# A change to a kernel

A Trainium2 kernel in raw Bass. Each change is traced through the code before it is run; then its result is given, and at the end why.

## The inputs

From the reference program:

~~~python
D_MODEL = 1024
BATCH = 1
SEQ = 512
DEPTH = 1
DEC_BATCH = 8
DEC_SEQ = 8
PAST_LEN = 1024
PAGE_SIZE = 128
HEAD_DIM = 64
MIX_WIDTH = D_MODEL
GROUP_WIDTH = MIX_WIDTH // 4
N_GROUP_HEADS = GROUP_WIDTH // HEAD_DIM
H_RWKV = N_GROUP_HEADS
H_FOX = N_GROUP_HEADS
H_MOBA = N_GROUP_HEADS
H_SB = N_GROUP_HEADS
H_ATT = H_FOX + H_MOBA + H_SB
RWKV_DECAY_RANK = 64
RWKV_A_RANK = 64
RWKV_GATE_RANK = 128
N_RWKV_COLS = 3 * GROUP_WIDTH + RWKV_DECAY_RANK + RWKV_A_RANK + RWKV_GATE_RANK
N_IN = N_RWKV_COLS + 3 * H_ATT * HEAD_DIM + H_FOX
D_FF = 4 * D_MODEL
MOBA_BLOCK = 256
MOBA_TOPK = 3
Q_BLOCK = 128
MOBA_Q_BLOCK = 64
RMS_EPS = 1e-6
RWKV_GN_EPS = 64e-5
RWKV_DECAY_OFFSET = 0.5
FORGET_BIAS = 3.0
POOL_NUM = 5
POOL_DEN = 4
kernel_name = 'hybrid_rwkv7_fox_moba_stickbreaking_step'
~~~

The reference program's inputs, by name, type and shape:

~~~text
x_prompt: float32 [1, 512, 1024]
x_sample: float32 [8, 8, 1024]
cache_kv: float32 [1, 80, 128, 2, 12, 64]
cache_logf: float32 [1, 80, 128, 4]
state_wkv: float32 [1, 8, 4, 64, 64]
state_shift: float32 [1, 8, 1024]
page_table: int32 [8, 8]
attn_norm: float32 [1, 1024]
w_in: float32 [1, 1024, 3332]
rwkv_mu: float32 [1, 1024]
rwkv_w0: float32 [1, 256]
rwkv_w_up: float32 [1, 64, 256]
rwkv_a0: float32 [1, 256]
rwkv_a_up: float32 [1, 64, 256]
rwkv_g_up: float32 [1, 128, 256]
rwkv_k_k: float32 [1, 256]
rwkv_k_a: float32 [1, 256]
rwkv_r_k: float32 [1, 4, 64]
rwkv_gn_w: float32 [1, 256]
rwkv_gn_b: float32 [1, 256]
q_norm: float32 [1, 8, 64]
k_norm: float32 [1, 8, 64]
b_forget: float32 [1, 4]
w_out: float32 [1, 1024, 1024]
mlp_norm: float32 [1, 1024]
w_mlp_up: float32 [1, 1024, 4096]
w_mlp_down: float32 [1, 4096, 1024]
~~~

## The kernel

This version passes the check below. Parts that the changes do not touch are left out, as marked.

~~~python
from contextlib import ExitStack
import numpy as np
import concourse.bass as bass
from concourse import mybir
F32 = mybir.dt.float32
I32 = mybir.dt.int32
F32R = mybir.dt.float32r
ALU = mybir.AluOpType
ACT = mybir.ActivationFunctionType
AX = mybir.AxisListType
D = 1024
SEQ, DB, DT = 512, 8, 8
# ... lines 13 to 88 left out
def build(nc, d, o):
    ctx = ExitStack()
    with ctx:
# ... lines 92 to 116 left out
        Wraw = sb("Wraw", [128, 2, 2048])
# ... lines 118 to 232 left out
        S21 = rc[:, 864:864 + 1024]
        S4 = us[:, 8:16, :].rearrange("p a t -> p (a t)")
# ... lines 235 to 352 left out
        s_sum = sem("s_sum")
        s_hi = sem("s_hi")
        s_lo = sem("s_lo")
# ... lines 356 to 375 left out
        in_raw = [sem(f"in_raw{i}") for i in range(2)]
# ... lines 377 to 421 left out
        NR = 4
        N_T = 4
        mlp = []
        for r in range(NR):
# ... lines 426 to 440 left out
        def quad_of(q):
            return 4 * (q // 8 - 1) + q % 8 if q >= 8 and q % 8 < 4 else None
# ... lines 443 to 465 left out
        def raw_block(q, i, j):
            return mlp_place(Wraw, q)[:, 4 * j:4 * j + 4, i * 128:(i + 1) * 128]
        def raw_pair(i, p):
            q = 8 * (i // 4 + 1) + i % 4
            if p == 1:
                return S21.rearrange("p (f k c) -> p f k c", f=2, k=4)
# ... lines 472 to 475 left out
        def token_order(r, n):
            return (4, 0, 1, 2, 3) if (r, n) != (NR - 1, 1) else (0, 1, 2, 3, 4)
# ... lines 478 to 526 left out
        def turned_at(u):
            return 6 if u < APART else 4
        def is_sb(u):
            return 0 <= u < NU and UNITS[u][1] >= 4
        NA, NG = NU + 2, 4
        NB_G = DB // NG_B
        V_OUT = NB_G * (NPG + 2) - 5
        MIX_AT = ((), (), (0,), (1, 2, 3), (4, 5))
        NU_K = NPG * 3
        NJ = NPG + 1
        L_AT = (2, 6, 10)
        AFTER = {n: [("L", L_AT.index(n))] for n in L_AT}
        ORDER = []
        for n in range(A_FROM):
            ORDER += [("R", n)] + AFTER.get(n, [])
        PLAN = """
            As0 R23 R24 R25 Ap0 Ay0 As1 R26 R27 Ap1 R28 R29 Ay1 As2 R30 R31 R32 R33 R34 R35 R36 R37 R38 Ap2 Ay2 R39
            R40 As3 R41 R42 Ap3 R43 R44 Ay3 R45 R46 As4 R47 R48 Ap4 R49 Ay4 As5 R50 R51 R52 R53 R54 R55 R56 R57 Ap5
            R58 R59 R60 R61 R62 R63 R64 Ay5 As6 R65 Ap6 Ay6 As7 B0 R66 Ap7 R67 R68 B1 Ay7 R69 R70 As8 R71 R72 Ap8
            Ay8 As9 R73 R74 G0 G1 Ap9 G2 K0 G3 K1 G4 Ay9 K2 As10 K3 Ap10 Ay10 K4 As11 K5 Ap11 K6 Ay11 K7 As12 K8
            Ap12 K9 K10 K11 Ay12 K12 K13 As13 K14 Ap13 K15 Ay13 As14 K16 K17 K18 Ap14 K19 Ay14 K20 K21 K22 As15 K23
            N0 S0 Ap15 Ay15 P0 M0 X0 As16 K24 Ap16 K25 K26 Q0 K27 Ay16 X1 K28 K29 As17 K30 Ap17 Ay17 K31 As18 X2 K32
            K33 Ap18 K34 Ay18 K35 K36 As19 V0 K37 K38 V1 Ap19 K39 Ay19 K40 As20 K41 V2 V3 Ap20 Ay20 K42 As21 V4 K43
            Ap21 K44 V5 Ay21 K45 K46 As22 V6 K47 N1 Ap22 V7 Ay22 S1 As23 V8 Ap23 V9 Ay23 P1 As24 Ap24 F0 O0 T0 M1 X3
            Ay24 As25 Q1 Ap25 O1 X4 X5 Ay25 O2 V10 O3 V11 V12 V13 V14 V15 V16 V17 V18 V19 F1 T1
        """
        KINDS = [t.rstrip("0123456789") for t in PLAN.split()]
        ORDER += [(kind, int(t[len(kind):])) for kind, t in zip(KINDS, PLAN.split())]
        PAGES = [(ORDER.index(("K", 3 * s)), "K", s) for s in range(NB_G * NPG)]
        PAGES += [(ORDER.index(("V", g * (NJ + 1) + p + 1)), "V", g * NPG + p) for g in range(NB_G) for p in range(NPG)]
        PAGES = [(kind, s) for at, kind, s in sorted(PAGES)]
        SPARE = {("V", NPG + 4): 4, ("V", NPG + 5): 5, ("V", NPG + 6): 6}
        RING = [x for x in PAGES if x not in SPARE]
        def page_slot(kind, s):
            return SPARE[kind, s] if (kind, s) in SPARE else RING.index((kind, s)) % 4
        def page_home(kind, s):
            return ring4[page_slot(kind, s)]
        def page_wait(eng, kind, s):
            at = page_slot(kind, s)
            same = [x for x in PAGES[:PAGES.index((kind, s)) + 1] if page_slot(*x) == at]
            eng.wait_ge(in_page[at], 64 * len(same))
        def load_pages(eng, kind, s):
            at = page_slot(kind, s)
            g, p = divmod(s, NPG)
            homes = [page_at(eng, (NG_B * g + bb) * NPG + p) for bb in range(NG_B)]
            if at == 4:
                eng.wait_ge(spt_ps, NJ)
            elif at > 4:
                eng.wait_ge(s_ps, NU)
                eng.wait_ge(zn_ps, 2)
            elif RING.index((kind, s)) >= 4:
                was, before = RING[RING.index((kind, s)) - 4]
                if was == "K":
                    eng.wait_ge(kt_ps, 6 * (before + 1))
                else:
                    eng.wait_ge(spv_ps, NJ * (before // NPG) + before % NPG + 1)
            for bb in range(NG_B):
                src = d["cache_kv"][0, homes[bb], :, int(kind == "V"), :, :]
                eng.dma_start(ring4[at][:, bb, :], src.rearrange("n t h c -> (n t) (h c)")).then_inc(in_page[at], 64 // NG_B)
        def load_forgets(eng, first, landed):
            for n in range(first, DB * NPG, 2):
                b, p = divmod(n, NPG)
                eng.dma_start(Call[4 * b:4 * b + 4, p * PAGE:(p + 1) * PAGE],
                              d["logf_t"][page_at(eng, n), :, :].rearrange("n h t -> (n h) t")).then_inc(landed, 16)
        def unit_of(u):
            s, x = divmod(u, 3)
            g, p = divmod(s, NPG)
            return s, g, p, x
        block = ctx.enter_context(nc.Block())
        @block.sync
        def _(sp):
            for i, (t0, nr) in enumerate(TILES):
                sp.dma_start(xin[0:nr, i, :], xrows(i)).then_inc(in_x[i], 16)
                if i == 0:
                    sp.dma_start(cst[:, :], d["cst"]).then_inc(in_cst, 16)
                    sp.dma_start(prm[:, :], d["prm"]).then_inc(in_prm, 16)
            def load_piece(i):
                if i >= 2:
                    sp.wait_ge(*piece_used(i - 2))
                c0, cols = P_COLS[i]
                sp.dma_start(piece_raw(i), w_in[:, :, c0:c0 + cols]).then_inc(in_w[i % 2], 16)
            def load_mlp(q):
                if q >= 4 and quad_of(q - 2) is not None:
                    sp.wait_ge(s_lo, N_T + 4 * quad_of(q - 2) + 3)
                elif q >= 4:
                    sp.wait_ge(w_hi, split_at(q - 2))
                    sp.wait_ge(w_lo, split_at(q - 2))
                    r, i = divmod(q - 2, 8)
                    if i >= 4:
                        n, g = divmod(i - 4, 2)
                        sp.wait_ge(*((y_ps, 10 * r + 5 * n + 1) if g else (dn_used, 4 * r + 2 * n + 1)))
                landed = in_up[q] if q < 2 else in_raw[q % 2]
                sp.dma_start(mlp_place(Wraw, q), mlp[q]).then_inc(landed, 16)
            for n in range(3):
                cols = slice(n * 128, (n + 1) * 128)
                sp.dma_start(piece_raw(0)[:, :, cols], w_in[:, :, cols]).then_inc(in_wp[n], 16)
            load_piece(1)
            sp.dma_start(rc[:, 0:RC_KEPT], d["rc"][:, 0:RC_KEPT]).then_inc(in_rc, 16)
            sp.dma_start(small[:, 128:192], d["shift0"]).then_inc(in_const, 16)
            sp.dma_start(pt_sb[:, :], d["page_table"].rearrange("(o b) n -> o (b n)", o=1)).then_inc(in_const, 16)
            sp.wait_ge(xT_ps, 5)
            sp.dma_start(lora[:, 0:256], d["lora_wa"]).then_inc(in_lora, 16)
            sp.dma_start(lora[:, 256:512], d["rwkv_g_up"][0]).then_inc(in_lora, 16)
            sp.dma_start(knorm, d["k_norm"].rearrange("l h d -> l (h d)").to_broadcast([128, 512])).then_inc(in_kn, 16)
            for i in range(2, 9):
                load_piece(i)
            sp.wait_ge(qkv_ps, 30)
            sp.dma_start(rc[:, RC_KEPT:], d["rc"][:, RC_KEPT:]).then_inc(in_rc, 16)
            sp.dma_start(Wf[:, prompt_c:prompt_c + N_PC], d["pcst"]).then_inc(in_pc, 16)
            sp.dma_start(X4[:, 0:1024], d["s0"]).then_inc(in_s0, 16)
            sp.wait_ge(cT_ready, 1)
            sp.dma_start(sums_out, cT).then_inc(cT_out, 16)
            sp.wait_ge(cT_out, 16)
            for h in range(4):
                sp.dma_start(cb[:, h, :], sums_out[h:h + 1, :].to_broadcast([128, SEQ])).then_inc(in_cb, 16)
            sp.wait_ge(in_const, 16 * 2)
            load_forgets(sp, 0, in_lf)
            sp.wait_ge(c_ps, AT["U", 1] + 1)
            load_pages(sp, "K", 0)
            sp.wait_ge(masked_ready, 2)
            sp.dma_start(rc[:, 0:N_SC], d["sc"]).then_inc(in_sc, 16)
            sp.wait_ge(c_ps, AT["SS", 1] + 1)
            load_pages(sp, "K", 1)
            sp.wait_ge(rw_done, 1)
            for kind, s in PAGES[2:-1]:
                load_pages(sp, kind, s)
            sp.wait_ge(pv_ps, NU)
            sp.dma_start(four(out_raw[1]), w_out_piece(1)).then_inc(in_wo[1], 16)
            load_pages(sp, *PAGES[-1])
            sp.wait_ge(spt_ps, NB_G * NJ)
            for i in range(2, 4):
                sp.dma_start(four(out_raw[i]), w_out_piece(i)).then_inc(in_wo[i], 16)
            sp.wait_ge(stored, 16 * 12)
            sp.wait_ge(yt_ps, NB_G)
            for t in OUT_TILES:
                sp.dma_start(x2[0:TILES[t][1], t, :], xrows(t)).then_inc(in_resid, 16)
            for q in range(2):
                load_mlp(q)
            sp.wait_ge(o_ps, 10)
            for q in range(2, NM):
                load_mlp(q)
            for i, (t0, nr) in enumerate(TILES):
                sp.wait_ge(y_ready, 10 * NR - 4 + i)
                sp.dma_start(orows("y", i, 0, D), x2[0:nr, i, :]).then_inc(y_stored, 16)
            sp.wait_ge(y_stored, 16 * 5)
            sp.wait_ge(stored, 16 * (5 + 5 + 2))
            sp.wait_ge(k_out, 16 * 5)
            sp.wait_ge(k_out1, 16 * 5)
            sp.wait_ge(shift_out, 16 * 2)
        @block.gpsimd
        def _(pool):
            pool.wait_ge(shift_ev, 1)
            pool.dma_start(o["shift_prompt"], shift_sb[0:1, :]).then_inc(shift_out, 16)
            pool.dma_start(o["shift_sample"], shift_sb[1:9, :]).then_inc(shift_out, 16)
            for g in (2, 3):
                pool.wait_ge(qk_normed, 5 * (g + 1))
                for i, (t0, nr) in enumerate(TILES):
                    c0 = (g - 2) * QC
                    pool.dma_start(orows("kv", i, c0, c0 + QC), ring[0:nr, g % 2, i, :]).then_inc((k_out, k_out1)[g - 2], 16)
            pool.wait_ge(qkv_ps, 30)
            pool.wait_ge(in_const, 16 * 2)
            load_forgets(pool, 1, in_lfp)
            pool.wait_ge(qkv_ev, 30)
            for i, (t0, nr) in enumerate(TILES):
                pool.dma_start(orows("kv", i, AW, 2 * AW).rearrange("n (h c) -> n h c", h=2),
                               ring[0:nr, :, i, :]).then_inc(stored, 16)
            pool.wait_ge(logf_ready, 1)
            for i, (t0, nr) in enumerate(TILES):
                pool.dma_start(orows("logf", i, 0, 4), logf[0:nr, 4 * i:4 * i + 4]).then_inc(stored, 16)
            pool.wait_ge(rw_done, 1)
            pool.dma_start(o["wkv_prompt"], X4[:, 3648:3776]).then_inc(stored, 16)
            pool.dma_start(o["wkv_sample"], X4[:, 0:1024]).then_inc(stored, 16)
# ... lines 699 to 704 stand in the diff
            pe.wait_ge(in_cst, 16)
            def turn_row(i):
                t0, nr = TILES[i]
                pe.wait_ge(xs_ready, i + 1)
                if i >= 2:
                    pe.wait_ge(h_f, i - 1)
                base = (i % 2) * 1024
                for k in range(KT):
                    last = turn(PS[:, base + k * 128:base + k * 128 + nr], xs[0:nr, i, k * 128:(k + 1) * 128],
                                ident[0:nr, 0:nr])
                last.then_inc(xT_ps, 1)
            for i in range(4):
                turn_row(i)
            def mm3(out, lhs, rhs, start, stop, skip=False):
                (lH, lL), (rH, rL) = lhs, rhs
                mm(out, lH, rH, start=start, stop=False, skip_group_check=skip)
                mm(out, lH, rL, start=False, stop=False, skip_group_check=skip)
                return mm(out, lL, rH, start=False, stop=stop, skip_group_check=skip)
            def normed(k, t):
                return HR[:, k, t], hL[k // 6][:, k % 6, t]
            def tile(g, t):
                n, i = N_AT[g, t], g + 3
                t0, nr = TILES[t]
                if n >= 4:
                    pe.wait_ge(qkv_ev, n - 3)
                if n == 2:
                    pe.wait_ge(p_ready, 8)
                bank = (n % 4) * 512
                if t == 4:
                    piece_wait(pe, i)
                elif t == 0:
                    pe.wait_ge(g_hi, 3 + i)
                    pe.wait_ge(g_lo, 3 + i)
                for k in range(KT):
                    if t < 4:
                        last = mm3(PS[:, bank:bank + QW[g]], normed(k, slice(t0, t0 + nr)),
                                   (piece_hi(i)[:, k, :], piece_lo(i)[:, k, :]), k == 0, k == KT - 1)
                        continue
                    for rows, c0, c1 in ((slice(0, NS), 0, QH), (slice(64, 64 + NS), QH, QW[g])):
                        last = mm(PS[rows, bank:bank + c1 - c0], hs[k // 6][:, k % 6, :], piece_raw(i)[:, k, c0:c1],
                                  start=(k == 0), stop=(k == KT - 1), skip_group_check=True)
                last.then_inc(qkv_ps, 1)
            def mixed_half(m, a):
                i, c = m // 3, slice((m % 3) * 128, (m % 3 + 1) * 128)
                if m < 3 or m % 3 == 0:
                    pe.wait_ge(g_hi, m + 1 if m < 3 else 3 + i)
                    pe.wait_ge(g_lo, m + 1 if m < 3 else 3 + i)
                if m >= 3:
                    pe.wait_ge(p_ready, m - 2)
                out = pair((m + 1) % 3 + 1)
                for k in range(KT):
                    last = mm3(out[:, a, :], (piece_hi(i)[:, k, c], piece_lo(i)[:, k, c]),
                               normed(k, slice(a * 288, (a + 1) * 288)), k == 0, k == KT - 1)
                return last
            pe.wait_ge(hT_ready, 3)
            mixed_half(0, 0)
            turn_row(4)
            mixed_half(1, 0)
            pe.wait_ge(hT_ready, 5)
            mixed_half(0, 1).then_inc(p_ps, 1)
            mixed_half(1, 1).then_inc(p_ps, 1)
            for m in range(2, 8):
                if m == 7:
                    tile(0, 4)
                mixed_half(m, 0)
                mixed_half(m, 1).then_inc(p_ps, 1)
            def turn_qk(g, tiles):
                for t in tiles:
                    t0, nr = TILES[t]
                    r = g * 5 + t
                    pe.wait_ge(qk_normed, r + 1)
                    if r >= 4:
                        pe.wait_ge(tr_ev, r - 3)
                    base = (4 + r % 4) * 512
                    for j in range(3):
                        last = turn(PS[:, base + j * 128:base + j * 128 + nr],
                                    ring[0:nr, g % 2, t, j * 128:(j + 1) * 128], ident[0:nr, 0:nr])
                    last.then_inc(tr_ps, 1)
            def head_sums(j0, slot_n):
                for a in range(2):
# ... lines 785 to 1223 left out
            def quad(i):
# ... lines 1225 to 1236 left out
                def forms(p):
                    pe.wait_ge(s_hi, N_T + 4 * i + p + 1)
                    pe.wait_ge(s_lo, N_T + 4 * i + p + 1)
# ... lines 1240 to 1248 left out
                if i == 0:
                    pe.wait_ge(s_lo, N_T)
# ... lines 1251 to 1305 left out
            for r in range(1, NR):
# ... lines 1307 to 1310 left out
        def _(act):
            steps = [0]
            def link(ins):
                steps[0] += 1
                ins.then_inc(a_step, 1)
                act.wait_ge(a_step, steps[0])
# ... lines 1317 to 1547 left out
                    act.wait_ge(spv_ps, NJ + 7)
                f(h2H[:, j, 0:SEQ], mixT[:, j, 0:SEQ], ACT.Copy).then_inc(mix_hi, 1)
            for what, i in ORDER:
                if what == "V" and i >= V_OUT:
                    if i == V_OUT:
                        act.wait_ge(zn_ev, 2)
                        split_out(1)
                    for n in MIX_AT[i - V_OUT]:
                        split_mix(n)
                if (what, i) == ("T", NB_G - 1):
                    split_mix(6)
                    split_mix(7)
                if what == "As":
                    if 1 <= i <= NU and not is_sb(i - 1):
                        weigh(i - 1)
                elif what == "Ap":
                    if i >= 2:
                        take_p(i - 2)
                    if is_sb(i):
                        soften(i)
                    if is_sb(i - 1):
                        weigh(i - 1)
                elif what == "R":
                    take_product(i)
                elif (what, i) == ("G", 0):
                    evacuated(act, len(STEPS))
                    f(slot(3), slot(3), ACT.Exp, scale=-0.5).then_inc(gnstd_ready, 1)
                elif what == "K":
                    take_keys(i)
                elif what == "P":
                    softplus(i)
                elif what == "X":
                    if i % 3 < 2:
                        soft_exp(i // 3, i % 3)
                    else:
                        stick_exp(i // 3)
                elif what == "F":
                    take_result(i)
                elif what == "T":
                    place_result(i)
            def split_hi(q):
                if q >= 4:
                    act.wait_ge(*buffer_used(q))
                if q < 2:
                    act.wait_ge(in_up[q], 16)
                else:
                    act.wait_ge(in_raw[q % 2], 16 * (q // 2))
                f(mlp_place(WH, q), mlp_place(Wraw, q), ACT.Copy).then_inc(w_hi, 1)
            split_out(2)
            split_out(3)
            def square_rows(p):
                i = OUT_TILES[p]
                t0, nr = TILES[i]
                act.wait_ge(o_ev, o_taken(p))
                f(xs[0:nr, i, :], x2[0:nr, i, :], ACT.Square, accum_out=ssq[0:nr, i:i + 1]).then_inc(x2_ssq, 1)
                act.wait_ge(x2_ssq, p + 1)
                f(rstd[:, i:i + 1], ssq[:, i:i + 1], ACT.Sqrt, scale=1.0 / D, bias=eps).then_inc(x2_std, 1)
            def split_h2(p):
                t0, nr = TILES[OUT_TILES[p]]
                act.wait_ge(h2_f, p + 1)
                f(h2H[:, :, t0:t0 + nr], h2f[:, p % 2, :, 0:nr], ACT.Copy).then_inc(h2_hi, 1)
            split_hi(0)
            square_rows(0)
            split_hi(1)
            square_rows(1)
            for p in range(2, 4):
                split_h2(p - 2)
                square_rows(p)
            split_h2(2)
            split_h2(3)
            square_rows(4)
            split_h2(4)
            def square_u(row, r, u, us_row):
                f(u, r, ACT.Square)
                f(us_row, r[:, SEQ:T], ACT.Square)
                f(u_high(row), r, ACT.Square).then_inc(u_hi, 1)
            def form_hi(i, p):
                r, j = i // 4 + 1, i % 4
                q = 8 * r + j
                act.wait_ge(*pair_free(i, p))
# ... lines 1628 to 1634 stand in the diff
                    ins = f(form_pair(WH, p), raw_pair(i, p), ACT.Copy)
                ins.then_inc(s_hi, 1)
            def copy_p1(i):
                act.wait_ge(g_ps, 7 * i + 1)
                if i:
                    act.wait_ge(c_sum, 4 * (i - 1) + 1)
                f(P1c, PS[:, quad_bank(i, 0) * 512:quad_bank(i, 0) * 512 + 288], ACT.Copy).then_inc(x_copied, 1)
            def relu_last(i):
                act.wait_ge(c_sum, 4 * i + 3)
                link(f(relu[:, 0, 288:T], relu[:, 0, 288:T], ACT.Relu))
            def relu_first(i):
                act.wait_ge(g_ps, 7 * i + 5)
                f(relu[:, 1, 0:288], PS[:, quad_bank(i, 0) * 512:quad_bank(i, 0) * 512 + 288], ACT.Relu).then_inc(x_copied, 1)
            def relu_crossed(i):
                act.wait_ge(c_sum, 4 * i + 4)
                link(f(crossed, crossed, ACT.Relu))
                act.wait_ge(x_copied, 2 * i + 2)
            def square_quad(i, odd):
                r, j = i // 4 + 1, i % 4
                f0 = 2 * j + odd
                act.wait_ge(u_lo, 8 * r + 2 * j)
                if j == 0:
                    act.wait_ge(y_ps, 10 * r)
                square_u(f0, relu[:, 1 - odd, :], uf[:, 1 - odd, :], us[:, f0, :])
            for n in range(8):
                act.wait_ge(u_ps, n + 1)
                f(halves(relu[:, n % 2, :]), pair(n % 4), ACT.Relu).then_inc(u_relu, 1)
                act.wait_ge(u_relu, n + 1)
                if n >= 2:
                    act.wait_ge(u_lo, n - 1)
                square_u(n, relu[:, n % 2, :], uf[:, n % 2, :], us[:, n, :])
                if n % 2:
                    split_hi(n // 2 + 2)
                if n >= 4:
                    act.wait_ge(s_sum, n - 3)
                    src = t_block(Tf, (6, 5, 6, 7)[n - 4])
                    f(t_block(TF, n - 4), src, ACT.Copy).then_inc(s_hi, 1)
            split_hi(6)
            split_hi(7)
            form_hi(0, 0)
            form_hi(0, 1)
            for r in range(1, NR):
                for j in range(4):
                    i = 4 * (r - 1) + j
                    if j == 0:
                        form_hi(i, 2)
                    form_hi(i, 3)
                    if j:
                        relu_crossed(i - 1)
                        square_quad(i - 1, 1)
                    copy_p1(i)
                    if j:
                        square_quad(i - 1, 0)
                    if j < 3:
                        form_hi(i + 1, 0)
                        form_hi(i + 1, 1)
                    else:
                        split_hi(8 * r + 4)
                    relu_last(i)
                    relu_first(i)
                    if j < 3:
                        form_hi(i + 1, 2)
                relu_crossed(i)
                square_quad(i, 1)
                square_quad(i, 0)
                for at in range(5, 8):
                    split_hi(8 * r + at)
                if r < NR - 1:
                    form_hi(i + 1, 0)
                    form_hi(i + 1, 1)
        @block.vector
        def _(dve):
            steps = [0]
            def link(ins):
                steps[0] += 1
                ins.then_inc(v_step, 1)
                dve.wait_ge(v_step, steps[0])
            tt, ts, stt = nc.vector.tensor_tensor, nc.vector.tensor_scalar, nc.vector.scalar_tensor_tensor
            copy, red, recip = nc.vector.tensor_copy, nc.vector.tensor_reduce, nc.vector.reciprocal
            ttr = nc.vector.tensor_tensor_reduce
            MUL, ADD, SUB, MAX, MIN = ALU.mult, ALU.add, ALU.subtract, ALU.max, ALU.min
# ... lines 1716 to 1736 left out
            def rows_low(i):
                t0, nr = TILES[i]
                dve.wait_ge(h_hi, i + 1)
                for n, k in enumerate((slice(0, 6), slice(6, 8))):
                    ins = tt(hL[n][:, :, t0:t0 + nr], hf[:, i % 2, k, 0:nr], HR[:, k, t0:t0 + nr].bitcast(F32), SUB)
                ins.then_inc(hT_ready, 1)
            def piece_low(i):
# ... lines 1744 to 1746 left out
                tt(piece_lo(i), piece_raw(i), piece_hi(i).bitcast(F32), SUB).then_inc(g_lo, 1)
            def first_low(n):
                dve.wait_ge(g_hi, n + 1)
                c = slice(n * 128, (n + 1) * 128)
                tt(piece_lo(0)[:, :, c], piece_raw(0)[:, :, c], piece_hi(0)[:, :, c].bitcast(F32), SUB).then_inc(g_lo, 1)
# ... lines 1752 to 1772 left out
            def mix(m):
# ... lines 1774 to 1776 left out
                tt(x[:, 1:SEQ], p[:, 0:SEQ - 1], p[:, 1:SEQ], SUB).then_inc(v_step, 1)
                ts(x[:, 0:1], p[:, 0:1], -1.0, None, MUL).then_inc(v_step, 1)
                tt(xs4[:, :, 1:DT], ps4[:, :, 0:DT - 1], ps4[:, :, 1:DT], SUB).then_inc(v_step, 1)
                tt(xs4[:, :, 0:1], shift0[:, m, :].unsqueeze(2), ps4[:, :, 0:1], SUB).then_inc(v_step, 1)
# ... lines 1781 to 1881 left out
            link(tt(slot(1), slot(0), slot(8), SUB))
            for a in range(2):
                for s, n, w in ((slot(0)[:, a, 0:SEQ], 8, CH), (slot(0)[:, a, SEQ:T], 8, DT)):
# ... lines 1885 to 1887 left out
                    ins = tt(y, x[:, :, w - 1:w].to_broadcast([128, n, w]), x, SUB)
# ... lines 1889 to 1953 left out
            def rwkv_steps():
                for kind, dst, m in (("LT", 0, R_SU), ("L", 2, None), ("ArbT", 11, R_IU), ("LkT", 7, R_SU), ("ArkT", 12, R_IU)):
                    for a in range(2):
                        src = take(kind, a)
                        if kind == "L":
                            dve.wait_ge(in_rc, 32)
                            link(tt(chunked(dst)[:, a], r3(src), mask64(R_L1), MUL))
                            tt(chunked(dst)[:, a], id64, chunked(dst)[:, a], SUB).then_inc(c_ev, 1)
# ... lines 1962 to 1967 left out
                for kind, dst in (("Vt", 14), ("KQt", 15), ("BEt", 17), ("KEt", 18)):
                    for a in range(2):
                        if kind in ("Vt", "KQt"):
                            if kind == "Vt":
                                link(tt(chunked(8)[:, a], chunked(0)[:, a], mask64(R_L1T), MUL))
                                link(tt(chunked(8)[:, a], id64, chunked(8)[:, a], SUB))
# ... lines 1974 to 1977 left out
                for lev in range(5):
# ... lines 1979 to 1983 left out
                    for k, x in ((("dX", 2), ("dXT", 8)) if lev < 4 else (("dXT", 8),)):
                        for a in range(2):
# ... lines 1986 to 1988 left out
                            tt(slot(x)[:, a, :], slot(x)[:, a, :], src, SUB).then_inc(c_ev, 1)
# ... lines 1990 to 2198 left out
            def mix_low(n):
# ... lines 2200 to 2203 left out
                tt(h2L[:, j, 0:SEQ], mixT[:, j, 0:SEQ], h2H[:, j, 0:SEQ].bitcast(F32), SUB).then_inc(mix_lo, 1)
            def first_out_low(h):
                dve.wait_ge(o_hi, 1)
                c = slice(h * 1024, (h + 1) * 1024)
                ins = tt(out_lo[1][:, c], out_raw[1][:, c], out_hi[1][:, c].bitcast(F32), SUB)
# ... lines 2209 to 2258 left out
            def out_low(i):
                dve.wait_ge(o_hi, i)
                dve.wait_ge(o_ps, OUTS.index((0, 1)) + 1)
                tt(out_lo[i], out_raw[i], out_hi[i].bitcast(F32), SUB).then_inc(o_lo, 1)
# ... lines 2263 to 2273 left out
                p, g = OUTS[n]
                t = OUT_TILES[p]
                t0, nr = TILES[t]
                dve.wait_ge(o_ps, n + 1)
                add_product(x2[0:nr, t, g * 512:(g + 1) * 512], o_bank(p, g), nr).then_inc(o_ev, 1)
            def split_lo(q):
                if q >= 4:
                    dve.wait_ge(*buffer_used(q))
                dve.wait_ge(w_hi, split_at(q))
                tt(mlp_place(WL, q), mlp_place(Wraw, q), mlp_place(WH, q).bitcast(F32), SUB).then_inc(w_lo, 1)
            def scale_rows(p):
                i = OUT_TILES[p]
                t0, nr = TILES[i]
                dve.wait_ge(x2_std, p + 1)
                link(recip(rstd[:, i:i + 1], rstd[:, i:i + 1]))
                ts(xs[0:nr, i, :], x2[0:nr, i, :], rstd[0:nr, i:i + 1], None, MUL).then_inc(x2s_ready, 1)
            def take_h2(p):
                t0, nr = TILES[OUT_TILES[p]]
                dve.wait_ge(h2_ps, p + 1)
                h = h2f[:, p % 2, :, 0:nr]
                if p >= 2:
                    dve.wait_ge(h2_hi, p - 1)
                for k in (0, 4):
                    ins = tt(h[:, k:k + 4, :], PS[:, h2_at(p, k):h2_at(p, k) + 512].rearrange("p (k t) -> p k t", k=4)[:, :, 0:nr],
                             prm[:, C_MN + k:C_MN + k + 4].unsqueeze(2).to_broadcast([128, 4, nr]), MUL)
                ins.then_inc(h2_f, 1)
            def h2_low(p):
                t0, nr = TILES[OUT_TILES[p]]
                h = h2f[:, p % 2, :, 0:nr]
                dve.wait_ge(h2_hi, p + 1)
                tt(h2L[:, :, t0:t0 + nr], h, h2H[:, :, t0:t0 + nr].bitcast(F32), SUB).then_inc(h2_ready, 1)
            for n in range(4):
                take_output(n)
            take_output(4)
            split_lo(0)
            scale_rows(0)
            take_output(5)
            split_lo(1)
            for p in range(1, 4):
                if p == 1:
                    take_h2(0)
                scale_rows(p)
                if p > 1:
                    take_h2(p - 1)
                take_output(5 + p)
                h2_low(p - 1)
            take_h2(3)
            take_output(9)
            h2_low(3)
            scale_rows(4)
            take_h2(4)
            h2_low(4)
            def square_low(m, f, u):
                dve.wait_ge(u_hi, m + 1)
                tt(u_low(f), u, u_high(f).bitcast(F32), SUB).then_inc(u_lo, 1)
            def h2_raw(n, j, a):
                return tt(t_block(Tf, n), h2_block(h2H, j, a).bitcast(F32), h2_block(h2L, j, a).bitcast(F32), ADD)
            def t_diff(n, x, y):
                return tt(t_block(Tf, n), t_block(Tf, x), t_block(Tf, y), SUB)
            def t_low(n, x):
                dve.wait_ge(s_hi, n)
                tt(t_block(TF, n + 3), t_block(Tf, x), t_block(TF, n - 1).bitcast(F32), SUB).then_inc(s_lo, 1)
            def turn_forms(n):
                if n == 1:
                    link(h2_raw(3, 0, 1))
                    link(h2_raw(7, 0, 0))
                    t_diff(6, 3, 7).then_inc(s_sum, 1)
                    dve.wait_ge(s_sum, 1)
                    t_low(1, 6)
                elif n == 2:
                    link(h2_raw(7, 1, 1))
                    t_diff(5, 7, 6).then_inc(s_sum, 1)
                    dve.wait_ge(s_sum, 2)
                elif n == 3:
                    t_diff(6, 7, 3).then_inc(s_sum, 1)
                    dve.wait_ge(s_sum, 3)
                    link(h2_raw(3, 1, 0))
                    t_low(3, 6)
                else:
                    t_diff(7, 3, 5).then_inc(s_sum, 1)
# ... lines 2354 to 2370 stand in the diff
                    ins = tt(form(WL, 6), S4.rearrange("p (k c) -> p k c", k=4), form(WH, 6).bitcast(F32), SUB)
                else:
                    ins = tt(form_pair(WL, p), raw_pair(i, p), form_pair(WH, p).bitcast(F32), SUB)
                ins.then_inc(s_lo, 1)
            def partial_sums(i):
                r, j = i // 4 + 1, i % 4
                X, Z, Y, B = (PS[:, quad_bank(i, n) * 512:quad_bank(i, n) * 512 + 288] for n in range(4))
                dve.wait_ge(x_copied, 2 * i + 1)
                dve.wait_ge(g_ps, 7 * i + 3)
                if i:
                    dve.wait_ge(c_sum, 4 * i)
                tt(U2, Z, P1c, ADD).then_inc(c_sum, 1)
                dve.wait_ge(c_sum, 4 * i + 1)
                tt(U3, Y, U2, ADD).then_inc(c_sum, 1)
                dve.wait_ge(c_sum, 4 * i + 2)
                dve.wait_ge(g_ps, 7 * i + 4)
                dve.wait_ge(u_hi, 8 * r + 2 * j)
                tt(relu[:, 0, 288:T], B, U3, ADD).then_inc(c_sum, 1)
            def crossed_sums(i):
                dve.wait_ge(g_ps, 7 * i + 7)
                src = PS[:, quad_bank(i, 2) * 512:(quad_bank(i, 2) + 2) * 512].rearrange("p (r t) -> p r t", r=2)[:, :, 0:288]
                tt(crossed, src, U2.unsqueeze(1).to_broadcast([128, 2, 288]), ADD).then_inc(c_sum, 1)
            def quad_low(i):
                r, j = i // 4 + 1, i % 4
                for odd in (1, 0):
                    square_low(8 * r + 2 * j + 1 - odd, 2 * j + odd, uf[:, 1 - odd, :])
            def take_down(r, n):
                for at, t in enumerate(token_order(r, n)):
                    t0, nr = TILES[t]
                    dve.wait_ge(y_ps, 10 * r + 5 * n + at + 1)
                    add_product(x2[0:nr, t, n * 512:(n + 1) * 512], y_bank(r, n, at), nr).then_inc(y_ready, 1)
            for n in range(8):
                square_low(n, n, uf[:, n % 2, :])
                if n % 2:
                    split_lo(n // 2 + 2)
                if n >= 4:
                    turn_forms(n - 3)
            for r in range(NR):
                if r:
                    for j in range(4):
                        i = 4 * (r - 1) + j
                        if j == 0:
                            form_lo(i, 2)
# ... lines 2414 to 2421 stand in the diff
                        if j < 3:
                            for p in range(3):
                                form_lo(i + 1, p)
                        else:
                            split_lo(8 * r + 4)
                    crossed_sums(i)
                    quad_low(i)
                    split_lo(8 * r + 5)
                split_lo(8 * r + 6)
# ... lines 2431 to 2437 stand in the diff
def _channels(a, n):
    return np.ascontiguousarray(np.asarray(a).reshape(n, 128).T)
def kernel(**inputs):
    import concourse.bacc as bacc
    from concourse.bass_utils import run_bass_kernel_spmd
    v = {k: np.ascontiguousarray(a) for k, a in inputs.items()}
    cst, rc, sc, pcst = constants()
    prm = np.zeros((128, N_PRM), np.float32)
    for name, c, n in (("attn_norm", C_AN, 8), ("mlp_norm", C_MN, 8), ("rwkv_mu", C_MU, 8), ("rwkv_w0", C_W0, 2),
                       ("rwkv_a0", C_A0, 2), ("rwkv_k_k", C_KK, 2), ("rwkv_k_a", C_KA, 2), ("rwkv_r_k", C_RK, 2),
                       ("rwkv_gn_w", C_GW, 2), ("rwkv_gn_b", C_GB, 2), ("q_norm", C_QN, 4)):
        prm[:, c:c + n] = _channels(v[name], n)
    prm[:, C_QN + 4:C_QN + 6] = 1
    prm[:, C_BM:C_BM + DB] = (np.arange(128)[:, None] % 64 // DT == np.arange(DB)[None, :])
    prm[:, C_BF:C_BF + 4] = v["b_forget"]
    arrays = {n: v[n] for n in ("x_prompt", "x_sample", "cache_kv", "page_table", "w_in", "rwkv_g_up", "k_norm",
                                "w_out", "w_mlp_up", "w_mlp_down")}
    arrays["logf_t"] = np.ascontiguousarray(v["cache_logf"][0].transpose(0, 2, 1))
    arrays["lora_wa"] = np.concatenate([v["rwkv_w_up"][0], v["rwkv_a_up"][0]], axis=0)
    arrays["shift0"] = np.ascontiguousarray(v["state_shift"][0].reshape(DB, 8, 128).transpose(2, 1, 0).reshape(128, 64))
    arrays["s0"] = np.ascontiguousarray(v["state_wkv"][0].reshape(DB, 2, 2, HD, HD).transpose(2, 4, 1, 0, 3).reshape(128, 1024))
    arrays.update(cst=cst, rc=rc, sc=sc, pcst=pcst, prm=prm)
    arrays = {n: np.ascontiguousarray(a) for n, a in arrays.items()}
    outs = {"y_prompt": (SEQ, D), "y_sample": (NS, D), "kv_prompt": (SEQ, 2 * AW), "kv_sample": (NS, 2 * AW),
            "logf_prompt": (SEQ, 4), "logf_sample": (NS, 4), "wkv_prompt": (128, 128), "wkv_sample": (128, 1024),
            "shift_prompt": (1, N_RW), "shift_sample": (DB, N_RW)}
    nc = bacc.Bacc("TRN2", target_bir_lowering=False, num_devices=1)
    d = {n: nc.dram_tensor(f"in_{n}", a.shape, mybir.dt.from_np(a.dtype), kind="ExternalInput").ap()
         for n, a in arrays.items()}
    o = {n: nc.dram_tensor(f"out_{n}", s, F32, kind="ExternalOutput").ap() for n, s in outs.items()}
    build(nc, d, o)
    r = run_bass_kernel_spmd(nc, [{f"in_{n}": a for n, a in arrays.items()}], core_ids=[0]).results[0]
    g = {n: np.asarray(r[f"out_{n}"]) for n in outs}
    wkv_p = g["wkv_prompt"].reshape(2, HD, 2, HD).transpose(2, 0, 3, 1).reshape(1, 1, 4, HD, HD)
    wkv_s = g["wkv_sample"].reshape(2, HD, 2, DB, HD).transpose(3, 2, 0, 4, 1).reshape(1, DB, 4, HD, HD)
    return (g["y_prompt"].reshape(1, SEQ, D), g["y_sample"].reshape(DB, DT, D),
            g["kv_prompt"].reshape(1, 1, SEQ, 2, H_ATT, HD), g["kv_sample"].reshape(1, DB, DT, 2, H_ATT, HD),
            g["logf_prompt"].reshape(1, 1, SEQ, 4), g["logf_sample"].reshape(1, DB, DT, 4),
            np.ascontiguousarray(wkv_p), np.ascontiguousarray(wkv_s),
            g["shift_prompt"].reshape(1, 1, N_RW), g["shift_sample"].reshape(1, DB, N_RW))
~~~

## The check

Each version is built for the chip and then run in the instruction-level simulator with its race detector on. The run must end, and the outputs must be finite and agree with the reference within bounds. A version can fail by a data race, a semaphore race, a deadlock, NaN or inf, wrong values, a read of memory that it has not written, or a refusal by the build. The simulator fills memory that was never written with NaN and refuses most reads of bytes that still belong to an earlier tile.

## Change 1, to the kernel above

~~~diff
--- before.py
+++ after.py
@@ -699,6 +699,19 @@
             pool.wait_ge(zn_ps, 2)
             pool.wait_ge(zn_ev, 2)
             pool.dma_start(four(out_raw[0]), w_out_piece(0)).then_inc(in_wo[0], 16)
+            tt = nc.gpsimd.tensor_tensor
+            ADD, SUB = ALU.add, ALU.subtract
+            s1, s2 = S21[:, 512:1024].rearrange("p (k c) -> p k c", k=4), S21[:, 0:512].rearrange("p (k c) -> p k c", k=4)
+            for i in range(4 * (NR - 1)):
+                q = 8 * (i // 4 + 1) + i % 4
+                pool.wait_ge(s_lo, N_T + 4 * i)
+                pool.wait_ge(in_raw[q % 2], 16 * (q // 2))
+                tt(s1, raw_block(q, 1, 0), raw_block(q, 1, 1), ADD).then_inc(s_sum, 1)
+                pool.wait_ge(s_sum, N_T + 4 * i + 1)
+                tt(raw_block(q, 1, 0), raw_block(q, 0, 0), raw_block(q, 1, 0), SUB).then_inc(s_sum, 1)
+                tt(s2, s1, raw_block(q, 0, 0), SUB).then_inc(s_sum, 1)
+                pool.wait_ge(s_sum, N_T + 4 * i + 3)
+                tt(S4.rearrange("p (k c) -> p k c", k=4), raw_block(q, 0, 1), s2, SUB).then_inc(s_sum, 1)
         @block.tensor
         def _(pe):
             mm, turn = nc.tensor.matmul, nc.tensor.transpose
@@ -1628,7 +1641,7 @@
                 if p == 2:
                     act.wait_ge(in_raw[q % 2], 16 * (q // 2))
                 else:
-                    act.wait_ge(s_sum, N_T + 3 * i + (1, 2, 0, 3)[p])
+                    act.wait_ge(s_sum, N_T + 4 * i + (2, 3, 0, 4)[p])
                 if p == 3:
                     ins = f(form(WH, 6), S4.rearrange("p (k c) -> p k c", k=4), ACT.Copy)
                 else:
@@ -2354,17 +2367,6 @@
                     dve.wait_ge(s_sum, 4)
                     t_low(2, 5)
                     t_low(4, 7)
-            def sum_forms(i):
-                r, j = i // 4 + 1, i % 4
-                q = 8 * r + j
-                s1, s2 = S21[:, 512:1024].rearrange("p (k c) -> p k c", k=4), S21[:, 0:512].rearrange("p (k c) -> p k c", k=4)
-                dve.wait_ge(s_lo, N_T + 4 * i)
-                dve.wait_ge(in_raw[q % 2], 16 * (q // 2))
-                link(tt(s1, raw_block(q, 1, 0), raw_block(q, 1, 1), ADD))
-                tt(raw_block(q, 1, 0), raw_block(q, 0, 0), raw_block(q, 1, 0), SUB).then_inc(s_sum, 1)
-                tt(s2, s1, raw_block(q, 0, 0), SUB).then_inc(s_sum, 1)
-                dve.wait_ge(s_sum, N_T + 3 * i + 2)
-                tt(S4.rearrange("p (k c) -> p k c", k=4), raw_block(q, 0, 1), s2, SUB).then_inc(s_sum, 1)
             def form_lo(i, p):
                 dve.wait_ge(s_hi, N_T + 4 * i + p + 1)
                 if p == 3:
@@ -2414,8 +2416,6 @@
                         else:
                             crossed_sums(i - 1)
                         form_lo(i, 3)
-                        if j < 3:
-                            sum_forms(i + 1)
                         if j:
                             quad_low(i - 1)
                         partial_sums(i)
@@ -2431,7 +2431,6 @@
                 take_down(r, 0)
                 split_lo(8 * r + 7)
                 if r < NR - 1:
-                    sum_forms(4 * r)
                     form_lo(4 * r, 0)
                     form_lo(4 * r, 1)
                 take_down(r, 1)
~~~

### Trace

1. The hunks, in order.
   - Pool: after its last DMA it gains a 12-trip loop. Each trip waits on `s_lo` and `in_raw`, does four `tensor_tensor` operations on `Wraw` blocks, `S21` (`rc`) and `S4` (`us`), and adds four increments of `s_sum`.
   - Act, `form_hi`: the wait changes from `N_T + 3*i + (1, 2, 0, 3)[p]` to `N_T + 4*i + (2, 3, 0, 4)[p]`.
   - Vector: the definition of `sum_forms` goes, with its waits on `s_lo`, `in_raw` and `s_sum` and one `link`.
   - Vector: the call `sum_forms(i + 1)` after `form_lo(i, 3)` goes.
   - Vector: the call `sum_forms(4 * r)` before `form_lo(4 * r, 0)` goes.

2. Are the operands legal on Pool? All are F32 SBUF views (`Wraw`, `rc`, `us`) of shape [128, 4, 128], and none is PSUM. Pool has add and subtract as elementwise `tensor_tensor`. `tt`, `ADD` and `SUB` are bound before the loop. `raw_block`, `S21`, `S4`, `NR = 4` and `N_T = 4` are at build level. Nothing here is refused.

3. Do the `s_sum` counts agree? Vector's `turn_forms` increments it four times, for n = 1..4.
   - Pool's trip 0 waits `s_lo >= 4`. The `s_lo` increments come from `t_low(1, 6)`, `t_low(3, 6)`, `t_low(2, 5)` and `t_low(4, 7)`, and the last two follow `dve.wait_ge(s_sum, 4)`. So Pool's first increment comes after all four of Vector's.
   - Trip 0: s1 gives 5, and Pool waits for 4 + 0 + 1 = 5. The S3 block gives 6, s2 gives 7, Pool waits for 7, and S4 gives 8.
   - Trip 5 starts at 24: s1 25, S3 26, s2 27, S4 28. Trip 11 starts at 48 and ends at 52.
   - Act's waits at i = 0 are 6 for p = 0, 7 for p = 1 and 8 for p = 3; at i = 11 they are 50, 51 and 52. They match.
   - S3 and s2 are issued without a wait between them. Each core takes its share of the instructions in turn, so s2 cannot finish on all eight cores before S3 does. The counts close.

4. Are the hazards inside a Pool trip closed? S3 overwrites `raw_block(q, 1, 0)`, which s1 read; the wait for +1 orders it. s2 reads s1, after the same wait. S4 reads s2 after the wait for +3. The Trainium skill's GPSIMD page warns that consecutive Pool instructions are no barrier between cores; the dependent ones here have a semaphore wait between them.

5. Does trip i+1 overwrite `S21` or `S4` while Act or Vector still reads trip i? It waits `s_lo >= 4 + 4*(i+1)`. Vector issues `form_lo` as p = 0, 1, 2, 3, each incrementing `s_lo` after waiting on `s_hi` for the matching Act copy. At 8, all four copies and all four subtractions of quad 0 are done. This closes.

6. Could the run deadlock? Vector's `form_lo(0, 0)` waits `s_hi >= 5`, Act's `form_hi(0, 0)` waits `s_sum >= 6`, and Pool needs `s_lo >= 4` and block 8 loaded. Block 8 loads on `w_hi`/`w_lo`, which do not need Pool's sums. Act's `form_hi(1, 0)` needs `s_sum >= 10`, so `s_lo >= 8`, which is `form_lo(0, 3)`; Vector issues that before `partial_sums(0)`, and Act issues `form_hi(0, 3)` before `form_hi(1, 0)`. No cycle shows. Pool's earlier DMA waits are for attention work that precedes the MLP.

7. Who else depended on the sums being in Vector's program order? The removed block finished its reads of the raw weights before the next `form_lo` on the same queue. The refill of `Wraw` is on sync: `load_mlp(q)` for a quad predecessor has
   `sp.wait_ge(s_lo, N_T + 4 * quad_of(q - 2) + 3)`
   and then `sp.dma_start(mlp_place(Wraw, q), mlp[q])`.
   For q = 10, `quad_of(8)` is 0, so the wait is `s_lo >= 7`: `form_lo(0, 0)`, `(0, 1)` and `(0, 2)`. The fourth, `form_lo(0, 3)`, is not covered, because it reads `S4` rather than `Wraw`.

8. Does `s_lo >= 7` cover every reader of block 8?
   - Act's p = 0 and p = 2 copies: yes, through `s_hi`.
   - Vector's p = 0 and p = 2 subtractions: yes.
   - Pool's s1, S3 and s2: yes. Act's p = 1 copy waited for `s_sum >= 7`, which is s2's increment.
   - Pool's fourth operation, `tt(S4..., raw_block(q, 0, 1), s2, SUB)`: it reads `Wraw` and raises `s_sum` to 8. Only `form_hi(0, 3)` waits for 8, and only `form_lo(0, 3)` follows that, raising `s_lo` to 8. The value 7 does not imply it.
   Before the change, S4 sat on Vector ahead of `form_lo(0, 0)`, so any later `s_lo` count followed its read. That link is now gone.

9. Is there another path from S4's read to the DMA of block 10? On sync, `load_mlp(9)` precedes it and, with `quad_of(7)` None, waits only on `w_hi`, `w_lo` and `y_ps`/`dn_used` for block 7. Act's p = 2 copy, `form_hi(0, 2)`, waits on `in_raw` in its branch and on `pair_free`, whose body is left out. `pair_free` guards the form buffer being overwritten; the printed consumers of S4's value are `form_hi(0, 3)` and after it, issued behind `form_hi(0, 2)`. Nothing printed brings the order in.

10. Do the two accesses overlap in bytes? `mlp_place(Wraw, q)` is addressed by the parity of q, as `in_raw[q % 2]` and the wait on `q - 2` show; its lines are left out. Blocks 8 and 10 share a slot, and the refill covers columns 0:128 of k rows 4:8, the bytes of `raw_block(8, 0, 1)`. The DMA writes while S4 may still read.

11. Other trips: q = 9 with load 11 (wait 11, S4 of i = 1 gives `s_sum` 12) has the same gap, and so do q = 10 with 12 and q = 27 with 29 (`s_lo` 51 against S4 of i = 11). Every quad has it.

12. Is it merely a matter of time? Pool's S4 over 512 elements is likely shorter than Act's p = 1 and p = 2 copies plus Vector's subtractions, so the values may come out right. The order is still not enforced, and the race detector judges order.

13. Does the first sum now run too early for `S21` or `S4`? Trip 0 moves from after `take_down(0, 0)` to soon after `s_lo` reaches 4. Users of `us[:, 8:16]` and of `rc` in that span are in lines left out, apart from `us[:, f0, :]` with f0 below 8. No verdict rests on this.

14. Weighing: counts, legality and liveness close. The refill of `Wraw` by `load_mlp` against Pool's S4 read has no ordering edge, in all 12 trips and on every schedule as an unordered pair. The forecast is a data race, first at block 10 against `raw_block(8, 0, 1)`.

Verdict before the run: it fails with a data race (chance of passing: 7 in 100).

### Result

The version failed with a data race.

~~~text
RaceCondition: Single-core race (core 0)
WRITE(Wraw) without proper synchronization with prior op READ(Wraw) which is Pool instruction #66, but this WRITE is only synchronized with Pool instructions through #65. The current op is SDMA packets on HWDGE queue of SP (qSPDynamicHW) engines 0,1,2,3,4,5,6,7,8,9,10,11,12,13,14,15 (#211 on engine 0).
Prior Instruction I-3109 :  PL TensorTensor wait:S[s_sum]>=7 out=[dt.float32@us_set+512:[[2304, 128], [1, 512]]] in=[dt.float32@Wraw_set+1024:[[4096, 128], [256, 4], [1, 128]], dt.float32@rc_set+864:[[2112, 128], [1, 512]]] op=AluOpType.subtract  update:S[s_sum]++1
Current Instruction I-2539 :  SP DMACopy wait:S[s_lo]>=7 out=[dt.float32@Wraw_set:[[4096, 128], [256, 8], [1, 256]]] in=[dt.float32@in_w_mlp_up_set+1536:[[4096, 128], [524288, 8], [1, 256]]] queue=qSPDynamicHW mode=Copy oob_is_err=True cce_op=AluOpType.bypass single_packet=False ant_dge_precooked=True  update:S[in_raw0]+=16
~~~

## Trying a fix

Steps 7 to 11 found this fault. Prior I-3109 is Pool #66, S4's read of `Wraw`, waiting for `s_sum` 7; current I-2539 is block 10's refill, waiting for `s_lo` 7. The refill needs `s_sum` 8, Pool's last increment, in `load_mlp`'s quad branch, which serves every quad.

~~~diff
--- before.py
+++ after.py
@@ -609,4 +609,5 @@
                 if q >= 4 and quad_of(q - 2) is not None:
                     sp.wait_ge(s_lo, N_T + 4 * quad_of(q - 2) + 3)
+                    sp.wait_ge(s_sum, N_T + 4 * quad_of(q - 2) + 4)
                 elif q >= 4:
                     sp.wait_ge(w_hi, split_at(q - 2))
~~~

The new wait is for 8 at block 10 and 52 at block 29, exactly the last increment of each Pool trip, so S4's read precedes the refill. S4 needs its own loaded block and earlier `s_lo` counts, never the waiting load, so no cycle appears. Pool's next increment follows the counted ones. The remaining risk is an early access to `rc` or `us` against left-out users, though trip 0 already ran through S4. Chance of passing: 88 in 100.

The patched version passed the check.

The run confirms that the added `s_sum` wait closes the reported pair and that no other fault or deadlock shows; the patched version was not run on a chip. It cures the fault at its place for all 12 quads and keeps the sums on Pool. It gives up only the refill's freedom to start before S4 has finished. The printed code shows no other place to mend.

## Why change 1 failed

The rule comes from the code's counts and the message: where compute engines read a buffer and no drain or barrier stands between, a refill has to wait for counts that each engine's last reader of it raises or that follow that reader's completion. Before the change, S4 stood on Vector ahead of `form_lo(0, 0)`, so in-order completion put its read before `s_lo` 5.

A chip is exposed too: the Trainium skill's architecture page says engines synchronize only through semaphores, so a DMA write may land during the read.

The trace in hindsight. Steps 7 and 8 decided it.

Step 13 is false in "to soon after `s_lo` reaches 4". Trip 0 also waits `in_raw[0] >= 64`, which block 8's load brings, and `load_mlp(8)` itself waits for `dn_used >= 3` as well as `w_hi` and `w_lo`. Step 6's "Block 8 loads on `w_hi`/`w_lo`" leaves that wait out.

Step 10 rested on the left-out `mlp_place`; the message confirms the overlap. Step 9 leaned on the left-out `pair_free`, and the message confirms that no order came from it. Step 12 was a timing guess, not run.

The pass of the patched version settles, for the check only, the doubts of steps 6 and 13 about deadlock and `S21`/`S4`.

To carry over. When an operation moves to another engine, recheck each buffer-release wait that had covered its reads or writes only through the old engine's program order. Follow the new completion semaphore to the count on which the refilling DMA waits.
